# A change to a kernel

A Trainium2 kernel in raw Bass. Each change is traced through the code before it is run; then its result is given, and at the end why.

## The inputs

From the reference program:

~~~python
D_MODEL = 1024
BATCH = 1
SEQ = 256
DEPTH = 2
N_HEADS = 16
HEAD_DIM = D_MODEL // N_HEADS
MOBA_BLOCK = 256
MOBA_TOPK = 3
Q_CHUNK = 32
ROPE_THETA = 10000.0
RWKV_HEAD = 64
RWKV_HEADS = D_MODEL // RWKV_HEAD
DECAY_LORA = 64
AAA_LORA = 64
GATE_LORA = 128
LNX_EPS = 64e-5
D_FF = ((8 * D_MODEL // 3 + 127) // 128) * 128
CONV_WIDTH = 3
N_MIXERS = 2
N_ATTN_LAYERS = (DEPTH + N_MIXERS - 1) // N_MIXERS
N_RWKV_LAYERS = DEPTH // N_MIXERS
RMS_EPS = 1e-6
_first_inputs = first_inputs
_narrow_inputs = first_inputs
CHUNK = 64
Q_BLOCK = 128
D_MIX = D_MODEL
LRU_WIDTH = D_MIX // 2
LRU_BLOCKS = 8
LRU_BLOCK_W = LRU_WIDTH // LRU_BLOCKS
CONV_W = 4
RG_C = 8.0
ATTN_WIDTH = D_MIX - LRU_WIDTH
DIFF_HEADS = 4
DIFF_VDIM = ATTN_WIDTH // DIFF_HEADS
DIFF_DH = DIFF_VDIM // 2
D_IN = 2 * LRU_WIDTH + 3 * ATTN_WIDTH
D_FF_2 = 3 * D_MODEL
N_EXPERTS = 8
TOP_K = 2
N_DENSE = (DEPTH + 1) // 2
N_MOE = DEPTH // 2
EPS = 1e-6
MAX_OFFSET_CHUNKS = 64
_drawn_inputs = setup_inputs
def setup_inputs(seed=0):
    out = dict(first_inputs(seed))
    for name, value in second_inputs(seed + 1).items():
        if name != "x":
            out[name + "_2"] = value
    return out
def setup_inputs(seed=0):
    import zlib
    import numpy as np
    out = dict(_drawn_inputs(seed))
    spreads = {}
    factors = {'ada_b_2': 8.0,
     'ln1_g_2': 8.0,
     'ln2_g_2': 8.0,
     'conv_b_2': 64.0,
     'gate_a_w_2': 64.0,
     'gate_a_b_2': 64.0,
     'gate_x_w_2': 48.984,
     'gate_x_b_2': 64.0,
     'lru_lambda_2': 63.072,
     'lam_q1_2': 8.0,
     'lam_k1_2': 8.0,
     'lam_q2_2': 8.0,
     'lam_k2_2': 8.0,
     'subln_g_2': 8.0,
     'moe_router_2': 3.509,
     'moe_w_gate_2': 3.381,
     'moe_w_up_2': 3.159,
     'moe_w_down_2': 3.151,
     'final_g_2': 8.39,
     'conv_w_2': 8.0}
    for name, (base, spread) in spreads.items():
        noise = np.random.default_rng([zlib.crc32(name.encode()), seed]).standard_normal(out[name].shape)
        drawn = base * np.exp(spread * noise) if base else spread * noise
        out[name] = __import__('jax').numpy.asarray(drawn.astype(out[name].dtype))
    for name, factor in factors.items():
        out[name] = (out[name] * factor).astype(out[name].dtype)
    return out
~~~

## The kernel

This version passes the check below. Parts that the changes do not touch are left out, as marked.

~~~python
from contextlib import ExitStack, contextmanager
import math
import numpy as np
import concourse.bass as bass
from concourse import mybir
# ... lines 6 to 11 stand in the diff
P = 128
T = 256
TT = T // P
D = 1024
KT = D // P
# ... lines 17 to 26 left out
DH = 64
CHUNKS = F2 // 512
EXPERT_BLOCKS = 6 * CHUNKS
CONST = {}
def const_table():
    cols, at = [], 0
    def add(name, a):
        nonlocal at
        CONST[name] = (at, a.shape[1])
        cols.append(a.astype(np.float32))
        at += a.shape[1]
    i = np.arange(P)
    row, col = i[:, None], i[None, :]
    add("ident", np.eye(P))
    add("rms_eps", np.full((P, 1), RMS_EPS))
    inv2 = np.float32(10000.0) ** (-np.arange(0, DH, 2, dtype=np.float32) / np.float32(DH))
    add("inv", np.tile(inv2.astype(np.float32)[:, None], (4, 1)))
    add("ones", np.ones((P, P)))
    rot = np.zeros((P, P))
# ... lines 46 to 49 left out
    inv = (1.0 / (np.float32(10000.0) ** (np.arange(0, DH, 2, dtype=np.float32) / np.float32(DH)))).astype(np.float32)
    ang = (np.arange(T, dtype=np.float32)[:, None] * inv[None, :]).astype(np.float32)
    ang = np.tile(ang.T, (4, 1))
    add("cos", np.cos(ang))
    add("sin", np.sin(ang))
    tri = np.where(col <= row, 0.0, -BIG)
    add("causal", np.concatenate([tri, np.zeros((P, P)), tri], 1))
    add("before", (row < col) * 1.0)
    add("iota", np.tile(col, (P, 1)))
    strict, incl = (row < col) * 1.0, (row <= col) * 1.0
    add("pairmask", np.concatenate([strict, incl, strict, incl], 1))
# ... lines 61 to 66 stand in the diff
def head_table():
    i = np.arange(P)
    pick = np.zeros((P, KT, HEADS))
# ... lines 70 to 72 left out
    spread = np.zeros((P, KT, P))
    spread[:HEADS] = pick.transpose(2, 1, 0)
    return np.ascontiguousarray(np.concatenate([pick.reshape(P, -1), spread.reshape(P, -1)], 1).astype(np.float32))
# ... lines 76 to 78 left out
VECTORS = [
# ... lines 80 to 125 left out
    for n, (name, at, rows, c) in enumerate(order):
# ... lines 127 to 133 left out
    for j, (kind, c, half) in enumerate(order):
# ... lines 135 to 146 left out
def vector_layout(inputs):
    rows = np.concatenate([np.asarray(inputs[name]).reshape(-1, P) for name, n in VECTORS])
# ... lines 149 to 151 left out
        self.sem, self.n = sem, 0
# ... lines 153 to 160 left out
def build(nc, a, out):
    with ExitStack() as ctx:
# ... lines 163 to 171 left out
        def open_joint():
            stack = ExitStack()
# ... lines 174 to 178 left out
        def sb(name, shape, dt=F32, stage=ctx):
            names[name] = names.get(name, 0) + 1
            if names[name] > 1:
                name = f"{name}_{names[name]}"
            return stage.enter_context(nc.sbuf_tensor(name, shape, dt))
        def sem(name):
            return ctx.enter_context(nc.semaphore(name))
        pb = [ctx.enter_context(nc.psum_tensor(f"bank{i}", [P, 512], F32)) for i in range(8)]
# ... lines 187 to 192 left out
        resid = sb("resid", [P, TT, D])
        xn = sb("xn", [P, TT, D])
        AT = sb("AT", [P, KT, T])
        stat = sb("stat", [P, 64])
        def const(name, lo=0, n=None):
            at, width = CONST[name]
            return cst[:, at + lo:at + lo + (width if n is None else n)]
# ... lines 200 to 214 left out
        normed = sem("normed")
# ... lines 216 to 220 left out
        ident = const("ident")
        first, ffn_plan = {}, {}
        moe_first = 0
        for (name, at, rows, c) in dense_order():
# ... lines 225 to 262 left out
        def feed(sp, upto=None):
# ... lines 264 to 304 left out
        class Norm:
# ... lines 306 to 330 left out
            def act_rows(self, act):
# ... lines 332 to 334 left out
                for t in range(TT):
                    bias = const("rms_eps")
                    for h, w in enumerate(self.halves[t]):
# ... lines 338 to 344 left out
                        if two and h == 0:
                            bias = stat[:, 4 + t:5 + t]
                            nc.scalar.activation(bias, stat[:, 2 * t:2 * t + 1], ACT.Identity, scale=1.0 / D,
                                                 bias=const("rms_eps")).then_inc(squares, 1)
# ... lines 349 to 374 left out
            def dve_rows(self, dve):
                for t in range(TT):
# ... lines 377 to 379 left out
                    for w in self.halves[t]:
                        nc.vector.tensor_scalar(xn[:, t, w], resid[:, t, w], root, None, ALU.mult).then_inc(normed, 1)
# ... lines 382 to 405 left out
            def pe(self, pe):
                done = self.normed
                for t in range(TT):
                    for w in self.halves[t]:
                        done += 1
                        pe.wait_ge(normed, done)
# ... lines 412 to 417 left out
        class TwoNorms(Norm):
# ... lines 419 to 428 left out
            def load(self, sp):
                sp.dma_start(self.final[:], a["norm_final"].rearrange("(a d) -> a d", a=1).broadcast_to([P, D])).then_inc(gain_in, 16)
            def added(self, dve, t, h):
# ... lines 432 to 435 left out
                nc.vector.tensor_tensor(xn[:, t, w], resid[:, t, w], self.final[:, w], ALU.mult).then_inc(normed, 1)
            def act_rows(self, act):
# ... lines 438 to 446 left out
                for t in range(TT):
                    for h in range(2):
# ... lines 449 to 457 left out
                        act.wait_ge(normed, self.weighed + 2 * t + h + 1)
                        square(t, h, xn, 10 + 2 * t + h)
                    act.wait_ge(normed, self.weighed + 2 * TT + t + 1)
# ... lines 461 to 467 left out
            def dve_rows(self, dve):
                col = lambda i, t: stat[:, i + t:i + t + 1]
                def first_root(t):
                    dve.wait_ge(rooted, self.rooted + 2 * t + 1)
                    dve_step.link(dve, nc.vector.reciprocal(col(6, t), col(6, t)))
                    nc.vector.scalar_tensor_tensor(col(16, t), col(6, t), 1.0 / D, col(6, t), ALU.mult, ALU.mult).then_inc(normed, 1)
                def second_root(t):
# ... lines 475 to 477 left out
                    for w in self.halves[t]:
                        nc.vector.tensor_scalar(xn[:, t, w], xn[:, t, w], col(18, t), None, ALU.mult).then_inc(normed, 1)
# ... lines 480 to 488 left out
        squares_made, roots_made, normed_made = [0], [0], [0]
# ... lines 490 to 581 left out
        C2 = float(np.round((TWO_PI - C1) * 2 ** 21) / 2 ** 21)
# ... lines 583 to 586 left out
        V = sb("Vr", [P, TT, D], stage=rwkv)
# ... lines 588 to 594 left out
        posb = sb("posb", [P, T], I32, stage=heads_stage)
        posq = sb("posq", [P, TT], I32, stage=heads_stage)
        fl = sb("fl", [P, 4, T], stage=heads_stage)
        cq = sb("cq", [P, TT], stage=heads_stage)
        lams = sb("lams", [P, 4, 2, DH], stage=heads_stage)
        dots = sb("dots", [P, 2, 2], stage=heads_stage)
# ... lines 601 to 607 stand in the diff
            ahead(SPLITS)
            with engine_programs() as block:
# ... lines 610 to 616 stand in the diff
                    sp.dma_start(cst[:, ROPE:], a["consts"][:, ROPE:]).then_inc(cst_rest, 16)
                    feed(sp)
# ... lines 619 to 625 left out
                @block.scalar
                def _(act):
# ... lines 628 to 634 stand in the diff
                @block.tensor
                def _(pe):
# ... lines 637 to 645 left out
        Va = sb("V", [P, TT, D], stage=heads_stage)
# ... lines 647 to 658 left out
        with ExitStack() as stage:
# ... lines 660 to 666 left out
            st = sb("st", [P, 8, 2, 6], stage=stage)
# ... lines 668 to 678 left out
            with engine_programs() as block:
# ... lines 680 to 683 left out
                def _(pe):
                    def score(p):
# ... lines 686 to 688 left out
                        for lo, hi, keys in ((0, P, P), (P, 384, T)):
                            for i in range(2):
                                rows = slice(DH * i, DH * i + DH)
# ... lines 692 to 746 left out
                def _(act):
                    def exps(p):
                        act.wait_ge(maxed, p + 1)
                        for i in range(2):
                            for t, (lo, hi) in enumerate(spans):
                                nc.scalar.activation(S[:, p % 2, i, lo:hi], S[:, p % 2, i, lo:hi], ACT.Exp, scale=sc,
                                                     bias=st[:, p, i, t:t + 1], accum_out=st[:, p, i, 2 + t:3 + t]).then_inc(exped, 1)
# ... lines 754 to 798 left out
                def _(dve):
# ... lines 800 to 863 left out
                    def first_half(p):
# ... lines 865 to 877 left out
                        ts(st[:, p, :, 0:2], st[:, p, :, 0:2], -sc, None, ALU.mult).then_inc(maxed, 1)
# ... lines 879 to 947 left out
        def ffn(name, no, then, norm, conv=None, scale=None, finished=None):
# ... lines 949 to 960 left out
            with ExitStack() as stage:
# ... lines 962 to 971 left out
                with engine_programs() as block:
                    @block.sync
                    def _(sp):
# ... lines 975 to 977 left out
                        sp.dma_start(silu_c[:], a["c_2"].broadcast_to([P, D])).then_inc(c_in, 16)
# ... lines 979 to 1233 left out
        with ExitStack() as stage:
# ... lines 1235 to 1249 left out
            with engine_programs() as block:
# ... lines 1251 to 1368 left out
                def _(act):
                    for c in range(4):
                        at_round(act, numbers[0], c, mix[:, 0])
                    for q in range(12):
# ... lines 1373 to 1394 left out
                        if q == 7:
# ... lines 1396 to 1399 left out
                            nc.scalar.activation(fac[:], fac[:], ACT.Exp, scale=CD).then_inc(exps, 1)
                            act.wait_ge(exps, 1)
# ... lines 1402 to 1408 stand in the diff
        q_done, q_copied, off_done, off_copied = (sem(n) for n in ("q_done", "q_copied", "off_done", "off_copied"))
        solved, handed, o_done, o_read = ([sem(f"{n}{i}") for i in range(2)] for n in ("solved", "handed", "o_done", "o_read"))
        W_TOP, U_TOP, W_LOW, U_LOW = 1, 2, 3, 4
        tok_done, tok_copied, s_done, s_copied = (sem(n) for n in ("tok_done", "tok_copied", "s_done", "s_copied"))
        late_in = sem("late_in")
# ... lines 1414 to 1419 left out
        Y = xn
        with ExitStack() as stage:
            Q32 = 32
            AD = sb("AD", [P, 32, 256], stage=stage)
            XT = sb("XT", [P, 32, DH], stage=stage)
            BE = ring[:].rearrange("p r n -> p (r n)").rearrange("p (h n) -> p h n", h=32)
            cells = lambda z, at: z[:].rearrange("p a b -> p (a b)")[:, 1024 * at:1024 * at + 1024].rearrange("p (a b) -> p a b", b=Q32)
            N, Z, X, Q = cells(AT, 0), cells(AT, 1), cells(xn, 0), cells(xn, 1)
            W, U = (AT[:, 4 * i:4 * i + 4, :].rearrange("p k t -> p (k t)").rearrange("p (a f n) -> p a f n", a=2, f=8) for i in range(2))
# ... lines 1429 to 1449 left out
            def root_of(act, c):
                act.wait_ge(y_var, c + 1)
                nc.scalar.activation(per_head(1, c), per_head(1, c), ACT.Sqrt, scale=1.0 / DH, bias=const("lnx_eps")).then_inc(y_root, 1)
            def bonus_term(dve, c):
                dve.wait_ge(late_in, 32)
# ... lines 1455 to 1473 left out
            with engine_programs() as block:
                @block.sync
                def _(sp):
                    sp.wait_ge(be_done, 8)
                    sp.dma_start(lw, a["rwkv_lnx_w"][0:1, :].broadcast_to([P, D])).then_inc(late_in, 16)
                    sp.dma_start(lb, a["rwkv_lnx_b"][0:1, :].broadcast_to([P, D])).then_inc(late_in, 16)
                    for par in range(2):
                        sp.wait_ge(o_done[par], 1)
                    feed(sp, n0 + 2)
# ... lines 1483 to 1492 stand in the diff
                        for f in range(4 * g, 4 * g + 4):
# ... lines 1494 to 1593 left out
                    for c in range(2):
                        for j in range(16):
                            for p in range(2):
                                rows, below = slice(DH * p, DH * p + 32), slice(DH * p + 32, DH * p + 64)
# ... lines 1598 to 1601 left out
                    for c in range(2):
                        pe.wait_ge(q_copied, c + 1)
                        for j in range(16):
                            for p in range(2):
                                rows, below = slice(DH * p, DH * p + 32), slice(DH * p + 32, DH * p + 64)
# ... lines 1607 to 1661 left out
                def _(act):
# ... lines 1663 to 1698 left out
                    for c in range(2):
                        act.wait_ge(off_done, c + 1)
                        for p in range(2):
                            rows = slice(DH * p, DH * p + 32)
# ... lines 1703 to 1718 left out
                def _(dve):
# ... lines 1720 to 1722 left out
                    for j, i in enumerate(FIRST_BE):
                        dve.wait_ge(be_done, j + 1)
                        for par in range(2):
                            ins = tt(BE[:, be(0, par, 2 * i):be(0, par, 2 * i) + 2, :].rearrange("p h n -> p (h n)"),
                                     pb[2 * i + par][:], const("pairmask"), ALU.mult)
                        ins.then_inc(be_masked, 1)
                    dve.wait_ge(ad_read, 4)
                    dve.wait_ge(bonus_done, 1)
                    for b in range(4):
# ... lines 1732 to 1738 stand in the diff
                        L(tt(o, N[:, w:, j:w].broadcast_to([P, n, w]), Z[:, j:w, 0:w].broadcast_to([P, n, w]), ALU.mult))
                        L(tt(Z[:, w:, 0:w], Z[:, w:, 0:w], o, ALU.subtract))
                    dve.wait_ge(bonus_done, 2)
                    for b in (0, 2):
                        rows = slice(32 * b, 32 * b + 32)
                        ins = nc.vector.transpose(X[rows, :, :].rearrange("p h c -> p c h"), Z[rows, :, :].rearrange("p r c -> p c r"))
# ... lines 1745 to 1748 left out
                    for b in (1, 3, 0, 2):
                        rows, cols = slice(32 * b, 32 * b + 32), slice(32 * (b % 2), 32 * (b % 2) + 32)
                        ins = nc.vector.transpose(XT[rows, :, cols].rearrange("p h r -> p r h"), Z[rows, :, :])
# ... lines 1752 to 1755 left out
                    mask = const("pairmask", 0, 256).rearrange("p (a n) -> p a n", a=1).broadcast_to([P, 4, 256])
                    incl = const("pairmask", C, C).rearrange("p (a n) -> p a n", a=1).broadcast_to([P, 16, C])
# ... lines 1758 to 1797 left out
        with ExitStack() as stage:
# ... lines 1799 to 1802 left out
            with engine_programs() as block:
# ... lines 1804 to 1833 left out
                def _(pe):
                    for par in range(2):
                        pe.wait_ge(o_read[par], 2)
                    for t in range(TT):
                        pe.wait_ge(y_ready, t + 1)
                        for b in range(4):
                            for i in range(2):
                                f = 2 * b + i
                                ins = nc.tensor.transpose(pb[b][:, i * T + t * P:i * T + (t + 1) * P],
                                                          Y[:, t, f * P:(f + 1) * P], ident)
# ... lines 1844 to 1857 left out
        final_gain = sb("norm_final", [P, D], stage=final_stage)
        norm = TwoNorms(final_gain, gain_of(0, 0), shift(0, 0), turns=4, then=first["win0"], look=2)
# ... lines 1860 to 1866 stand in the diff
        lru_conv = sem("lru_conv")
        lru_gate = sem("lru_gate")
# ... lines 1869 to 1877 left out
        def mixer(l, no, then, norm):
# ... lines 1879 to 1882 left out
            with ExitStack() as stage:
                QK = sb(f"QK{l}", [P, 8, T], stage=stage)
                V = sb(f"V{l}", [P, TT, 512], stage=stage)
                xp = sb(f"xp{l}", [P, 4, T + 3], stage=stage)
# ... lines 1887 to 1890 left out
                e2, th = (xn[:, i, :].rearrange("p (f t) -> p f t", f=4) for i in range(2))
# ... lines 1892 to 1895 left out
                S = AT[:].rearrange("p k t -> p (k t)").rearrange("p (h c n) -> p h c n", h=2, c=2)
                st = sb(f"st{l}", [P, 4, 2, 3, TT], stage=stage)
# ... lines 1898 to 1905 left out
                with engine_programs() as block:
# ... lines 1907 to 1909 left out
                    @block.gpsimd
                    def _(pool):
# ... lines 1912 to 1920 stand in the diff
                                               a[name][l, par::2].rearrange("n h k -> h n k")).then_inc(lru_in, 16)
                    @block.tensor
                    def _(pe):
# ... lines 1924 to 1930 left out
                        def rotation(b):
# ... lines 1932 to 1934 left out
                            nc.tensor.matmul(pb[2][:], const("rot"), raw[:, b % 2, :], start=True, stop=True).then_inc(rot2, 1)
# ... lines 1936 to 1948 left out
                        def score(h):
# ... lines 1950 to 1952 left out
                            for t in range(TT):
                                for c in range(2):
                                    rows = slice(DH * c, DH * c + DH)
# ... lines 1956 to 2024 left out
                    def _(act):
# ... lines 2026 to 2041 left out
                        def exps(h):
                            act.wait_ge(d_maxed, 4 * l + h + 1)
                            for c in range(2):
                                for t in range(TT):
                                    w = slice(t * T, (t + 1) * T)
                                    nc.scalar.activation(S[:, h % 2, c, w], S[:, h % 2, c, w], ACT.Exp, scale=sc,
                                                         bias=st[:, h, c, 0, t:t + 1],
                                                         accum_out=st[:, h, c, 1, t:t + 1]).then_inc(d_exped, 1)
# ... lines 2050 to 2099 left out
                        nc.scalar.activation(ov[:], ov[:], ACT.Sqrt, scale=1.0 / P, bias=const("rms_eps")).then_inc(o_root, 1)
# ... lines 2101 to 2105 left out
                    def _(dve):
# ... lines 2107 to 2113 left out
                        def with_sin(b):
                            dve.wait_ge(rot2, 4 * l + b + 1)
                            L(nc.vector.tensor_tensor(three(rs[:, b % 2, :]), three(pb[2][:]), sin, ALU.mult))
                            to = (0, 4, 2, 6)[b]
                            nc.vector.tensor_tensor(QK[:, to:to + 2, :].rearrange("p f t -> p (f t)"), rc[:, b % 2, :],
# ... lines 2119 to 2125 stand in the diff
                            for ft in range(4):
                                w = v("conv_w_2", (l * 4 + 3 - i) * 4 + ft)
                                src, dst = xp[:, ft, 3 - i:3 - i + T], xc[:, ft, :]
# ... lines 2129 to 2136 left out
                        def first_half(h):
# ... lines 2138 to 2151 left out
                            nc.vector.tensor_scalar(st[:, h, :, 0, :], st[:, h, :, 0, :], -sc, None, ALU.mult).then_inc(d_maxed, 1)
# ... lines 2153 to 2213 left out
                        for c in range(2):
                            w = slice(2 * c, 2 * c + 2)
                            nc.vector.tensor_tensor(AT[:, w, :], xc[:, w, :], yr[:, w, :], ALU.mult).then_inc(at_ready[c], 1)
# ... lines 2217 to 2226 left out
                        for b in range(2):
                            nc.vector.tensor_scalar(AT[:, 4 + 2 * b:6 + 2 * b, :].rearrange("p f t -> p (f t)"), pb[b][:],
# ... lines 2229 to 2238 left out
        norm = Norm(gain_of(1, 0), shift(1, 0), turns=6, then=first["win1"], look=2)
        ffn(2, no, first["win1"], norm, scale=gates[0][:, 1, :], finished=1)
# ... lines 2241 to 2247 stand in the diff
        slot_no = sb("slot_no", [P, 2, TT, EXPERTS])
# ... lines 2249 to 2254 stand in the diff
            lg = sb("lg", [P, TT, E], stage=stage)
            w3 = [sb(f"w3_{i}", [P, TT, E], stage=stage) for i in range(6)]
            m = sb("m", [P, 8, TT], stage=stage)
            cn = sb("cn", [P, 4, E], stage=stage)
# ... lines 2259 to 2268 left out
            with engine_programs() as block:
                @block.sync
# ... lines 2271 to 2276 stand in the diff
                    pool.memset(yacc[:], 0.0).then_inc(m_y, 4)
                @block.tensor
                def _(pe):
                    pe.wait_ge(columns, 8)
                    pe.wait_ge(late_in, 48)
                    for t in range(TT):
                        for k in range(KT):
                            ins = nc.tensor.matmul(pb[0][:, t * E:(t + 1) * E], AT[:, k, t * P:(t + 1) * P], router[:, k, :],
# ... lines 2285 to 2288 left out
                    nc.tensor.matmul(pb[1][:, 0:E], const("before"), sel[:, 0, :], start=True, stop=True)
                    nc.tensor.matmul(pb[1][:, E:2 * E], const("before"), sel[:, 1, :], start=True, stop=False)
                    nc.tensor.matmul(pb[1][:, E:2 * E], const("ones"), sel[:, 0, :], start=False, stop=True)
                    nc.tensor.matmul(pb[1][:, 2 * E:3 * E], const("ones"), sel[:, 0, :], start=True, stop=False)
                    nc.tensor.matmul(pb[1][:, 2 * E:3 * E], const("ones"), sel[:, 1, :], start=False, stop=True).then_inc(routed, 1)
# ... lines 2294 to 2300 left out
                def _(dve):
# ... lines 2302 to 2327 left out
                    L(ts(w3[4][:].rearrange("p t e -> p (t e)"), pb[1][:, 0:TT * E], 1.0, None, ALU.add))
# ... lines 2329 to 2331 left out
                    L(ts(cn[:, 0, :], pb[1][:, 2 * E:3 * E], float(P), None, ALU.is_gt))
                    L(nc.vector.tensor_tensor_scan(cn[:, 1, :], const("ones", 0, E), cn[:, 0, :], 0.0, ALU.mult, ALU.add))
                    L(tt(cn[:, 2, :], cn[:, 1, :], cn[:, 0, :], ALU.subtract))
                    dve_step.mark(nc.vector.tensor_copy(info[0:1, 0:E], cn[0:1, 0, :]))
                    dve_step.mark(nc.vector.tensor_copy(info[0:1, E:2 * E], cn[0:1, 2, :]))
                    dve_step.mark(nc.vector.tensor_copy(info[0:1, 2 * E:3 * E], cn[0:1, 1, :]))
# ... lines 2338 to 2343 stand in the diff
            sg = sb("msg", [P, 2, 512], stage=stage)
            hh = sb("mhh", [P, 2, 512], stage=stage)
            xp = [sb(z, [P, KT, P], F32R, stage) for z in ("xg_hi", "xg_lo")]
            hT = [sb(z, [P, 2, 512], F32R, stage) for z in ("hT_hi", "hT_lo")]
            oe = [sb(z, [P, D], F32R, stage) for z in ("moe_hi", "moe_lo")]
            first_use = {key: j for j, key in enumerate(order)}
            CH = CHUNKS
# ... lines 2351 to 2359 left out
            def gather(pe, n):
                pe.wait_ge(m_sel, n + 1)
                for b in range(2):
                    for k in range(4):
                        f = 4 * b + k
# ... lines 2365 to 2370 stand in the diff
                    pe.wait_ge(m_oe, s * 2 + 2)
                for b in range(2):
                    if t:
                        pe.wait_ge(m_y, s * 4 + (5 + b))
                    nc.tensor.matmul(pb[6 + b][:], ST[:, t * P:(t + 1) * P], oe[0][:, b * 512:(b + 1) * 512],
                                     start=True, stop=False)
                    nc.tensor.matmul(pb[6 + b][:], ST[:, t * P:(t + 1) * P], oe[1][:, b * 512:(b + 1) * 512],
                                     start=False, stop=True).then_inc(m_sc, 1)
            def pe_pass(pe, e, n, second, span, kind):
                if kind == "extra":
                    gather(pe, n)
                pe.wait_ge(m_xlo, n + 1)
                def up(name, c, bank):
                    for half in range(2):
                        arrival(pe, n, (name, c, half))
                        slot = slot_of[name, c, half]
                        for k in range(4):
                            for x, w in PARTS:
                                ins = nc.tensor.matmul(bank[:], xp[x][:, 4 * half + k, :], split[w][:, slot, k * 512:(k + 1) * 512],
                                                       start=(half == 0 and k == 0 and w + x == 0),
                                                       stop=(half == 1 and k == 3 and x == 1))
                        ins.then_inc(used, 1)
                for i in range(CH + 1):
# ... lines 2394 to 2399 stand in the diff
                    if i:
                        c = i - 1
                        pe.wait_ge(m_h, n * CH + i)
                        if c == 1:
                            pe.wait_ge(m_gtc, n + 1)
                        for q in range(4):
                            ins = nc.tensor.transpose(pb[4 + c % 2][:, q * P:(q + 1) * P], hh[:, c % 2, q * P:(q + 1) * P], ident)
                        ins.then_inc(m_t, 1)
                    if i < CH:
                        if i >= 2:
                            pe.wait_ge(m_h, n * CH + (i - 1))
                        up("up", i, pb[2 + i % 2])
                    if i == 0:
                        if kind != "extra":
                            scatter(pe, n, 1)
# ... lines 2415 to 2422 stand in the diff
                        pe.wait_ge(m_hlo, n * CH + i)
                        for half in range(2):
                            arrival(pe, n, ("down", c, half))
                            slot = slot_of["down", c, half]
                            for f in range(2):
                                q = 2 * half + f
                                for x, w in PARTS:
                                    for b in range(2):
                                        ins = nc.tensor.matmul(pb[6 + b][:], hT[x][:, c % 2, q * P:(q + 1) * P],
                                                               split[w][:, slot, f * D + b * 512:f * D + (b + 1) * 512],
                                                               start=(c == 0 and q == 0 and w + x == 0),
                                                               stop=(c == CH - 1 and q == 3 and x == 1))
                            ins.then_inc(used, 1)
                if kind != "main":
# ... lines 2437 to 2444 left out
            def act_gathered(act, n):
                act.wait_ge(m_gath, n * 2 + 1)
# ... lines 2447 to 2451 left out
                nc.scalar.copy(xp[0][:], xg[:]).then_inc(m_xhi, 1)
            def act_pass(act, e, n, second, span, kind):
# ... lines 2454 to 2457 left out
                for i in range(CH + 1):
                    if i < CH:
                        hi_to(first_use["gate", i, 1] + 3)
                        act.wait_ge(used, after(n, ("gate", i, 1)))
                        if i >= 2:
                            act.wait_ge(m_h, n * CH + (i - 1))
                        nc.scalar.activation(sg[:, i % 2, :], pb[i % 2][:], ACT.Silu).then_inc(m_sg, 1)
                    if i:
                        c = i - 1
                        act.wait_ge(m_t, n * CH + i)
# ... lines 2468 to 2472 left out
                    if i == 0:
                        act.wait_ge(m_gt, n + 1)
                        nc.scalar.copy(ST[:], pb[5][:, 0:T]).then_inc(m_gtc, 1)
# ... lines 2476 to 2481 left out
                act.wait_ge(used, after(n, ("down", CH - 1, 1)))
                act.wait_ge(m_sc, n * 4 + 4)
                for b in range(2):
                    nc.scalar.copy(oe[0][:, b * 512:(b + 1) * 512], pb[6 + b][:]).then_inc(m_oh, 1)
                hi_to(span[1])
            def select(dve, e, n, second):
# ... lines 2488 to 2490 left out
                ins.then_inc(m_sel, 1)
            def dve_gathered(dve, n):
                dve.wait_ge(m_gath, n * 2 + 2)
# ... lines 2494 to 2497 left out
                dve.wait_ge(m_xhi, n + 1)
                nc.vector.tensor_tensor(xp[1][:], xg[:], xp[0][:].bitcast(F32), ALU.subtract).then_inc(m_xlo, 1)
# ... lines 2500 to 2506 left out
            def keep_gate(dve, e, s):
                if s is not None:
                    dve.wait_ge(m_y, s * 4 + 8)
                nc.vector.tensor_copy(gcol[:], gate_w[:, :, bass.ds(e, 1)]).then_inc(m_gc, 1)
            def dve_pass(dve, e, n, second, span, kind):
                lo_to = up_to(moe_lo, dve, n, span)
                if kind == "extra":
# ... lines 2514 to 2516 left out
                for i in range(CH + 1):
                    if i < CH:
                        lo_to(first_use["gate", i, 1] + 3)
                    if i == 0 and kind != "extra":
                        dve.wait_ge(m_gc, n + 1)
                        add_results(dve, n, 0)
                    if i:
                        c = i - 1
                        dve.wait_ge(m_ht, n * CH + i)
                        nc.vector.tensor_tensor(hT[1][:, c % 2, :], pb[4 + c % 2][:], hT[0][:, c % 2, :].bitcast(F32),
                                                ALU.subtract).then_inc(m_hlo, 1)
                    if i < CH:
                        lo_to(first_use["up", i, 1] + 3)
                        dve.wait_ge(m_sg, n * CH + (i + 1))
                        dve.wait_ge(used, after(n, ("up", i, 1)))
# ... lines 2532 to 2537 stand in the diff
                        keep_gate(dve, e, n)
                    if i == 2 and kind == "main":
                        dve.wait_ge(m_gt, n + 1)
                        select(dve, e + 1, n + 1, False)
                    if 0 < i < CH:
                        lo_to(first_use["down", i - 1, 1] + 3)
                lo_to(first_use["down", CH - 1, 1] + 2)
                if kind == "main":
                    dve_gathered(dve, n + 1)
                lo_to(first_use["down", CH - 1, 1] + 3)
                dve.wait_ge(used, after(n, ("down", CH - 1, 1)))
                for b in range(2):
                    w = slice(b * 512, (b + 1) * 512)
                    dve.wait_ge(m_oh, n * 2 + (b + 1))
                    nc.vector.tensor_tensor(oe[1][:, w], pb[6 + b][:], oe[0][:, w].bitcast(F32), ALU.subtract).then_inc(m_oe, 1)
                lo_to(span[1])
                if kind != "main":
                    dve.wait_ge(m_gc, n + 2)
                    add_results(dve, n + 1, 0)
                    add_results(dve, n + 1, 1)
            def second_passes(eng, one_pass):
                total = eng.value_load(info[0:1, 3 * E - 1:3 * E], min_val=0, max_val=E)
                with eng.If(total > 0):
                    with eng.Fori(0, E) as e:
                        over = eng.value_load(info[0:1, bass.ds(e, 1)], min_val=0, max_val=1)
                        with eng.If(over > 0):
                            rank = eng.value_load(info[0:1, bass.ds(e + E, 1)], min_val=0, max_val=E - 1)
                            one_pass(eng, e, rank + E, True, (0, EXPERT_BLOCKS), "extra")
            def sp_second(sp, e, n, second, span, kind):
                for j in range(EXPERT_BLOCKS):
                    load(sp, e, n, j)
            with engine_programs() as block:
                @block.sync
                def _(sp):
                    with sp.Fori(0, E - 1) as e:
# ... lines 2573 to 2579 left out
                    for j in range(RING, EXPERT_BLOCKS):
                        load(sp, E - 1, E - 1, j)
                    second_passes(sp, sp_second)
                @block.gpsimd
# ... lines 2584 to 2590 stand in the diff
                    one_pass(eng, E - 1, E - 1, False, (SPLITS, EXPERT_BLOCKS), "last")
                    second_passes(eng, one_pass)
# ... lines 2593 to 2599 stand in the diff
                    act_gathered(act, 0)
                    all_passes(act, act_pass)
# ... lines 2602 to 2609 left out
            gain = sb("final_gain", [P, D], stage=stage)
            with engine_programs() as block:
                @block.sync
                def _(sp):
                    sp.dma_start(gain[:], a["final_g_2"].rearrange("(a d) -> a d", a=1).broadcast_to([P, D])).then_inc(gain_in, 16)
                    for t in range(TT):
                        sp.wait_ge(normed, normed_made[0] + t + 1)
                        sp.dma_start(out[0, t * P:(t + 1) * P, :], resid[:, t, :]).then_inc(late_in, 16)
                    sp.wait_ge(late_in, 80)
                @block.scalar
                def _(act):
                    nc.scalar.activation(stat[:, 8:9], const("rms_eps"), ACT.Sqrt)
                    for t in range(TT):
                        act.wait_ge(summed, sums[0] + t + 1)
                        nc.scalar.activation(xn[:, t, :], resid[:, t, :], ACT.Square, accum_out=stat[:, t:t + 1]).then_inc(squares, 1)
                        act.wait_ge(squares, squares_made[0] + t + 1)
                        nc.scalar.activation(stat[:, t:t + 1], stat[:, t:t + 1], ACT.Sqrt, scale=1.0 / D,
                                             bias=const("rms_eps")).then_inc(rooted, 1)
                @block.vector
                def _(dve):
                    for t in range(TT):
                        dve_step.link(dve, nc.vector.tensor_tensor(yacc[:, t, :], yacc[:, t, :], gates[1][:, 1, :], ALU.mult))
                        nc.vector.tensor_tensor(resid[:, t, :], resid[:, t, :], yacc[:, t, :], ALU.add).then_inc(summed, 1)
                    dve.wait_ge(gain_in, 32)
                    for t in range(TT):
                        dve.wait_ge(rooted, roots_made[0] + t + 1)
                        dve_step.link(dve, nc.vector.reciprocal(stat[:, t:t + 1], stat[:, t:t + 1]))
                        nc.vector.scalar_tensor_tensor(resid[:, t, :], resid[:, t, :], stat[:, t:t + 1], gain[:],
                                                       ALU.mult, ALU.mult).then_inc(normed, 1)
_OUT = (1, T, D)
# ... lines 2640 to 2655 left out
~~~

## The check

Each version is built for the chip and then run in the instruction-level simulator with its race detector on. The run must end, and the outputs must be finite and agree with the reference within bounds. A version can fail by a data race, a semaphore race, a deadlock, NaN or inf, wrong values, a read of memory that it has not written, or a refusal by the build. The simulator fills memory that was never written with NaN and refuses most reads of bytes that still belong to an earlier tile.

## Change 1, to the kernel above

~~~diff
--- before.py
+++ after.py
@@ -6,6 +6,7 @@
 F32 = mybir.dt.float32
 F32R = mybir.dt.float32r
 I32 = mybir.dt.int32
+U32 = mybir.dt.uint32
 ALU = mybir.AluOpType
 ACT = mybir.ActivationFunctionType
 AX = mybir.AxisListType.X
@@ -61,6 +62,7 @@
     add("headones", (row // DH == col // DH) * 1.0)
     add("headsel", np.stack([i < DH, i >= DH], 1) * 1.0)
     add("lnx_eps", np.full((P, 1), LNX_EPS))
+    add("token", np.stack([i, i + P], 1))
     add("iota8", np.tile(np.arange(8)[None], (P, 2)))
     return np.ascontiguousarray(np.concatenate(cols, 1))
 CONSTS = const_table()
@@ -601,7 +603,7 @@
         sp8 = sb("sp8", [P, 6, 8], stage=heads_stage)
         stages = open_joint()
         with ExitStack() as stage:
-            x_in = sem("x_in")
+            rows_moved = sem("rows_moved")
             early_in = sem("early_in")
             norm = Norm(lambda f: v("norm_mix", f), turns=0, then=0, look=1, joined=False)
             no = norm.no
@@ -610,7 +612,7 @@
                 @block.sync
                 def _(sp):
                     sp.dma_start(cst[:, 0:EARLY], a["consts"][:, 0:EARLY]).then_inc(early_in, 16)
-                    sp.dma_start(resid[:], a["x"][0].rearrange("(t p) d -> p t d", p=P)).then_inc(x_in, 16)
+                    sp.dma_start(resid[:], a["x"][0].rearrange("(t p) d -> p t d", p=P)).then_inc(rows_moved, 16)
                     feed(sp, 3)
                     sp.dma_start(cst[:, EARLY:ROPE], a["consts"][:, EARLY:ROPE]).then_inc(cst_in, 16)
                     feed(sp, 5)
@@ -628,7 +630,7 @@
                     act.dma_start(vec[:], a["vectors"]).then_inc(setup_in, 16)
                     act.wait_ge(early_in, 16)
                     nc.scalar.activation(stat[:, 8:9], const("rms_eps"), ACT.Sqrt)
-                    act.wait_ge(x_in, 16)
+                    act.wait_ge(rows_moved, 16)
                     norm.act_rows(act)
                     act.wait_ge(setup_in, 16)
                     norm.act_columns(act)
@@ -1402,7 +1404,7 @@
                             nc.scalar.activation(Ls, Ls, ACT.Exp, scale=-CD).then_inc(exps, 1)
                     round_to(act, n0)
         ad_done, ad_read, be_done, be_read, be_masked = (sem(n) for n in ("ad_done", "ad_read", "be_done", "be_read", "be_masked"))
-        inv_clear = sem("inv_clear")
+        cleared = sem("cleared")
         bonus_out = sem("bonus_out")
         x_ready = sem("x_ready")
         xt_ready = sem("xt_ready")
@@ -1483,10 +1485,10 @@
                 @block.gpsimd
                 def _(pool):
                     pool.wait_ge(bonus_done, 1)
-                    pool.memset(Z.rearrange("p a b -> p (a b)"), 0.0).then_inc(inv_clear, 1)
-                    pool.wait_ge(inv_clear, 1)
-                    pool.memset(AT[:].rearrange("p a b -> p (a b)")[:, 1024:2048:33], 1.0).then_inc(inv_clear, 1)
-                    pool.memset(XT[:], 0.0).then_inc(inv_clear, 1)
+                    pool.memset(Z.rearrange("p a b -> p (a b)"), 0.0).then_inc(cleared, 1)
+                    pool.wait_ge(cleared, 1)
+                    pool.memset(AT[:].rearrange("p a b -> p (a b)")[:, 1024:2048:33], 1.0).then_inc(cleared, 1)
+                    pool.memset(XT[:], 0.0).then_inc(cleared, 1)
                 @block.tensor
                 def _(pe):
                     def four_products(c, g, part, base):
@@ -1732,7 +1734,7 @@
                         rows = slice(32 * b, 32 * b + 32)
                         dve_step.mark(nc.vector.transpose(N[rows, :, :], AD[rows, :, 32 * b:32 * b + 32].rearrange("p h j -> p j h")))
                     dve_step.wait(dve)
-                    dve.wait_ge(inv_clear, 3)
+                    dve.wait_ge(cleared, 3)
                     for j in range(31):
                         n, w = 31 - j, j + 1
                         o = outer[:, 0:n * w].rearrange("p (a b) -> p a b", a=n)
@@ -1860,7 +1862,6 @@
         ffn(1, no, first["win0"], norm, conv=1, finished=0)
         final_stage.close()
         lru_in = sem("lru_in")
-        pads_clear = sem("pads_clear")
         win_read = sem("win_read")
         rot2 = sem("rot2")
         rotated2 = sem("rotated2")
@@ -1912,9 +1913,9 @@
                         pool.wait_ge(summed, begun)
                         for b in bd:
                             ins = pool.memset(b[:], 0.0)
-                            ins.then_inc(pads_clear, 1)
-                        pool.memset(xp[:, :, 0:3], 0.0).then_inc(pads_clear, 1)
-                        pool.wait_ge(pads_clear, 3 * l + 3)
+                            ins.then_inc(cleared, 1)
+                        pool.memset(xp[:, :, 0:3], 0.0).then_inc(cleared, 1)
+                        pool.wait_ge(cleared, 3 * l + 6)
                         for b, name in zip(bd, ("gate_a_w_2", "gate_x_w_2")):
                             for par in range(2):
                                 pool.dma_start(b[DH * par:DH * par + DH, :, DH * par:DH * par + DH],
@@ -2119,7 +2120,7 @@
                                                     rs[:, b % 2, :], ALU.add).then_inc(rotated2, 1)
                         def conv(i):
                             if i == 0:
-                                dve.wait_ge(pads_clear, 3 * l + 3)
+                                dve.wait_ge(cleared, 3 * l + 6)
                                 dve.wait_ge(win_read, 10 * l + X1 + 1)
                             else:
                                 dve_step.wait(dve)
@@ -2241,7 +2242,7 @@
         mixer(1, norm.no, moe_first - 2, lambda: Norm(gain_of(1, 1), shift(1, 1), turns=7, parts=False))
         m_sel, m_gath, m_xg, m_gt, m_gtc, m_sg, m_h = (sem("m_" + n) for n in ("sel", "gath", "xg", "gt", "gtc", "sg", "h"))
         m_t, m_ht, m_oe, m_sc, m_y = (sem("m_" + n) for n in ("t", "ht", "oe", "sc", "y"))
-        m_xhi, m_xlo, m_hlo, m_oh, m_gc, m_st = (sem("m_" + n) for n in ("xhi", "xlo", "hlo", "oh", "gc", "st"))
+        m_xhi, m_xlo, m_hlo, m_oh, m_gc = (sem("m_" + n) for n in ("xhi", "xlo", "hlo", "oh", "gc"))
         routed = sem("routed")
         r_exp = sem("r_exp")
         r_top = sem("r_top")
@@ -2249,6 +2250,10 @@
         gate_w = sb("gate_w", [P, TT, EXPERTS])
         info = sb("info", [1, 3 * EXPERTS], I32)
         yacc = sb("yacc", [P, TT, D])
+        rows_at = sb("rows_at", [P, 1], I32)
+        kept_rows = nc.dram_tensor("kept_rows", (T, D), F32).ap()
+        row_found, rows_in = sem("row_found"), sem("rows_in")
+        row_read = sem("row_read")
         E = EXPERTS
         with ExitStack() as stage:
             router = sb("router", [P, KT, E], stage=stage)
@@ -2271,6 +2276,9 @@
                 def _(sp):
                     sp.wait_ge(summed, sums[0])
                     sp.dma_start(router[:], a["moe_router_2"][0].rearrange("(k p) n -> p k n", p=P)).then_inc(late_in, 16)
+                    sp.wait_ge(normed, normed_made[0])
+                    for t in range(TT):
+                        sp.dma_start(kept_rows[t * P:(t + 1) * P, :], xn[:, t, :]).then_inc(rows_moved, 16)
                 @block.gpsimd
                 def _(pool):
                     pool.wait_ge(summed, sums[0])
@@ -2338,6 +2346,7 @@
         close_joint(stages)
         with ExitStack() as stage:
             xg = sb("xg", [P, KT, P], stage=stage)
+            rows = sb("rows", [P, D], stage=stage)
             Sel = sb("Sel", [P, TT, P], stage=stage)
             ST = sb("ST", [P, T], F32R, stage)
             gcol = sb("gcol", [P, TT, 1], stage=stage)
@@ -2365,6 +2374,19 @@
                         for t in range(TT):
                             ins = nc.tensor.matmul(pb[2 * b][:, k * P:(k + 1) * P], xn[:, t, f * P:(f + 1) * P], Sel[:, t, :],
                                                    start=(t == 0), stop=(t == 1))
+                    ins.then_inc(m_gath, 1)
+            def find_rows(pe, n):
+                pe.wait_ge(m_sel, n + 1)
+                pe.wait_ge(m_sg, n * CH - (CH - 3))
+                for t in range(TT):
+                    ins = nc.tensor.matmul(pb[0][:, 0:1], Sel[:, t, :], const("token", t, 1), start=(t == 0), stop=(t == 1))
+                ins.then_inc(row_found, 1)
+            def turn_rows(pe, n):
+                pe.wait_ge(rows_in, n * 16)
+                for b in range(2):
+                    for k in range(4):
+                        f = 4 * b + k
+                        ins = nc.tensor.transpose(pb[2 * b][:, k * P:(k + 1) * P], rows[:, f * P:(f + 1) * P], ident)
                     ins.then_inc(m_gath, 1)
             def scatter(pe, s, t):
                 if t == 0:
@@ -2394,6 +2416,8 @@
                     if i < CH:
                         if i >= 2:
                             pe.wait_ge(m_sg, n * CH + (i - 1))
+                        if i == 4 and kind == "main":
+                            pe.wait_ge(row_read, n + 1)
                         up("gate", i, pb[i % 2])
                     if i == 0 and kind != "extra":
                         scatter(pe, n, 0)
@@ -2415,8 +2439,10 @@
                         for t in range(TT):
                             ins = nc.tensor.transpose(pb[5][:, t * P:(t + 1) * P], Sel[:, t, :], ident)
                         ins.then_inc(m_gt, 1)
+                    if i == 3 and kind == "main":
+                        find_rows(pe, n + 1)
                     if i == CH and kind == "main":
-                        gather(pe, n + 1)
+                        turn_rows(pe, n + 1)
                     if i:
                         if c == 0:
                             pe.wait_ge(m_y, n * 4 + 8)
@@ -2532,6 +2558,9 @@
                         if i >= 2:
                             dve.wait_ge(m_t, n * CH + (i - 1))
                         nc.vector.tensor_tensor(hh[:, i % 2, :], sg[:, i % 2, :], pb[2 + i % 2][:], ALU.mult).then_inc(m_h, 1)
+                    if i == 3 and kind == "main":
+                        dve.wait_ge(row_found, n + 1)
+                        nc.vector.tensor_copy(rows_at[:], pb[0][:, 0:1]).then_inc(row_read, 1)
                     if i == 0 and kind != "extra":
                         add_results(dve, n, 1)
                     if i == 0:
@@ -2584,7 +2613,11 @@
                 def _(pool):
                     for z in oe:
                         pool.memset(z[:].bitcast(F32), 0.0).then_inc(m_oe, 1)
-                    pool.memset(ST[:].bitcast(F32), 0.0).then_inc(m_st, 1)
+                    pool.memset(ST[:].bitcast(F32), 0.0).then_inc(cleared, 1)
+                    pool.wait_ge(rows_moved, 48)
+                    for e in range(E - 1):
+                        pool.wait_ge(row_read, e + 1)
+                        pool.indirect_dma_start(rows[:], None, kept_rows, bass.IndirectOffsetOnAxis(ap=rows_at[:].bitcast(U32), axis=0)).then_inc(rows_in, 16)
                 def all_passes(eng, one_pass):
                     with eng.Fori(0, E - 1) as e:
                         one_pass(eng, e, e, False, (SPLITS, EXPERT_BLOCKS + SPLITS), "main")
@@ -2593,7 +2626,7 @@
                 @block.tensor
                 def _(pe):
                     gather(pe, 0)
-                    pe.wait_ge(m_st, 1)
+                    pe.wait_ge(cleared, 10)
                     all_passes(pe, pe_pass)
                 @block.scalar
                 def _(act):
~~~

### Trace

1. Hunks in order.
 - `U32` is defined.
 - Constant `token`, `[128, 2]`, is added before `iota8`.
 - `x_in` becomes `rows_moved` (declaration, x load, ScalarE wait).
 - `inv_clear` becomes `cleared` (declaration, three Pool increments, Pool wait for 1, VectorE wait for 3).
 - `pads_clear` goes; the mixer increments `cleared` and waits for `3 * l + 6` (Pool and VectorE).
 - `m_st` goes.
 - New: `rows_at` `[128,1]` I32, DRAM `kept_rows` `[256,1024]`, semaphores `row_found`, `rows_in`, `row_read`.
 - Sync stores `xn` into `kept_rows`.
 - New SBUF `rows` `[128,1024]`.
 - New `find_rows` (bank 0, column 0) and `turn_rows` (banks 0 and 2).
 - PE waits on `row_read` before gate 4, calls `find_rows` at i = 3, and `turn_rows` replaces `gather` at i = CH.
 - VectorE copies bank 0 to `rows_at` at i = 3.
 - Pool increments `cleared` for ST, waits `rows_moved` 48, and runs seven indirect DMAs.
 - PE waits `cleared` 10.

2. `cleared` by count. The RWKV stage gives Z 1, then the strided AT memset and XT: 3, and VectorE waits 3. Mixer 0: `bd` is zipped with two names, so two memsets plus `xp` give 6, and the wait is 3·0+6 = 6. Mixer 1 gives 9, wait 9. ST gives 10, and PE waits 10. The totals agree.
 Could a later increment satisfy an earlier wait? All are Pool's. Mixer Pool work starts behind `pool.wait_ge(summed, begun)`. In the MoE, Pool first passes `pool.wait_ge(summed, sums[0])`, after mixer 1's residual, which depends on its conv. The wait for 3 precedes the whole RWKV output. Closed.

3. `rows_moved`: the x load gives 16, and ScalarE waits 16. The two stores bring it to 48, and Pool waits exactly 48. The Trainium skill warns that two DMAs sharing a semaphore make intermediate values meaningless; here, of the two stores, only the full total is read. The stores follow `sp.wait_ge(normed, normed_made[0])`, far behind the x wait by data dependence. Closed.

4. Is `normed_made[0]` the right number at the store? Its update is in omitted lines. The passing final stage waits for `normed_made[0] + t + 1` to mean its own first writes, and no `Norm` is created in the printed lines between the router stage and there. The printed number is therefore the count after the `turns=7` norm. The router load is issued before this wait, so the router does not hang on it. The next write of `xn` is the final `Square`, behind `summed` and hence behind the MoE passes; those needed `rows_in`, which needed 48. No race on `xn`.

5. `token`: `i` is still `np.arange(P)`, since `headsel` stacks it the same way, so the stack is `[128, 2]` with columns p and p+128. `kept_rows[t * P:(t + 1) * P]` receives `xn[:, t, :]`, so row t·128+p matches. The constant's load belongs to the early-stage DMAs; the exact piece and its wait lie partly in omitted lines, but `find_rows` runs behind VectorE work that uses the neighbouring `iota8` columns or later ones.

6. CH = 3072/512 = 6. `find_rows(pe, n + 1)` in pass n waits `m_sel` ≥ n+2. VectorE's `select(dve, e + 1, n + 1, False)` is at its i = 2, before its i = 3, so it is not behind anything PE holds back. The second wait is `(n+1)*6 - 3` = 6n+3: gates 0, 1, 2 consumed.
 Pass 0 gives 3; pass 3 gives 21; pass 6 gives 39. Gate 2 was the last use of bank 0, and gate 3 sits in bank 1. Bank 0 is then free of ScalarE reads. `start=(t == 0)` clears bits of a bank with no open group. Closed.

7. Can gate 4 collide with the VectorE read of bank 0? PE at i = 4 executes `pe.wait_ge(row_read, n + 1)` before `up("gate", 4, ...)`, and VectorE increments `row_read` on the copy itself. Between these, PE works in banks 6 and 7 only (down, c = 2). No bank conflict.

8. Cycle check at i = 3. VectorE produces hT low for c = 2, then hh 3 (needs up 3 and `m_sg` 6n+4), then waits `row_found` n+1. PE has issued gate 3 and up 3 before `find_rows`, whose waits are `m_sel` (VectorE i = 2) and `m_sg` 6n+3 (gate 2). The down step after `find_rows` needs `m_hlo` 6n+3, already given at VectorE's i = 3 before the new wait. PE's gate 4 needs `row_read`, which needs only `row_found`. No cycle.

9. Index content. Each occupied column of `Sel` names one token if `Sel` is 0/1; its writing lines are left out, but the old gather produced copies of `xn` with it and the weight travels separately in `gcol`, so 0/1 fits. Sums to 255 in fp32 are exact and the I32 copy converts them. An empty slot yields 0, a valid row: the slot then holds row 0 instead of zeros. Does that leak? Scatter multiplies by `ST`, the transpose of `Sel`, whose row for an empty slot is zero, and the values are finite. No effect.

10. Pool loop: seven trips, e = 0..6, waiting `row_read` 1..7. VectorE increments once per main pass, and the loop `Fori(0, E - 1)` has seven. Each indirect DMA adds 16, and `turn_rows(pe, n + 1)` waits 16(n+1): 16, 64 at n = 3, 112 at the end. The issue is on Pool, which the Trainium skill assigns to indirect DMA; neither operand is PSUM.

11. Reuse of `rows`: DMA e+1 follows `row_read` e+2, which follows `row_found` from PE in pass e+1, issued after the `turn_rows` transposes of pass e. The Trainium skill states that matmuls complete in program order on TensorE, so those reads ended. Reuse of `rows_at`: the next VectorE write is behind that same `row_found`, and PE had already waited for the preceding DMA's full `rows_in`. Both are ordered.

12. `turn_rows` writes banks 0 and 2 without the old `m_sel` wait. At i = 6 PE has passed `m_h` ≥ 6n+6, so hh 4 and 5 are done: up 4 (bank 2) is read, and silu 4 (bank 0) preceded hh 4. Layout: transposing `rows[:, f*P...]` gives features by slots, the shape of the old product. `ins.then_inc(m_gath, 1)` sits in the loop over b, two per pass as before: 2 from `gather(pe, 0)`, then 4, up to 16. `act_gathered` and `dve_gathered` waits still fit. Extra passes still use `gather` on intact `xn`.

13. Sel is now read at i = 3; VectorE waits for `row_found` there, and the next main-pass select waits for `m_gt` in the following pass, after `find_rows` in PE order. No write-after-read fault.

14. Memory and names. `rows` adds 4096 bytes per partition, `rows_at` and `token` a few; the total cannot be formed from what is printed. Tiles after `rows` shift up 4 KiB; Pool's early memsets of `oe` and `ST` move further from the small router tiles at the base. The name `rows` is reused as a local slice inside other functions only; `turn_rows` and the Pool program read the build-level tensor. Semaphores rise by one net: three added, `pads_clear` and `m_st` gone.

15. Nothing found fails on the printed lines. The riskiest new access is bank 0 at i = 3, held by `pe.wait_ge(m_sg, n * CH - (CH - 3))` in front and `pe.wait_ge(row_read, n + 1)` behind. What remains is the uncounted 4 KiB and the builder's treatment of the indirect operand. The forecast is a pass.

Verdict before the run: it passes the check (chance of passing: 77 in 100).

### Result

The version passed the check. It also gave the right result on a Trainium2 chip.

## Why change 1 passed

A near version failed with a semaphore race:

~~~text
SemaphoreRace: PE (I-12727) waits for semaphore $202 late_in >= 48, which can be met by SP (I-12715) (incremented it to 48) and also by SP (I-12718) (incremented it to 80): on hardware the wait may pass after either.
~~~

From that version to this one:

~~~diff
--- before.py
+++ after.py
@@ -604,5 +604,5 @@
         stages = open_joint()
         with ExitStack() as stage:
-            x_in = sem("x_in")
+            rows_moved = sem("rows_moved")
             early_in = sem("early_in")
             norm = Norm(lambda f: v("norm_mix", f), turns=0, then=0, look=1, joined=False)
@@ -613,5 +613,5 @@
                 def _(sp):
                     sp.dma_start(cst[:, 0:EARLY], a["consts"][:, 0:EARLY]).then_inc(early_in, 16)
-                    sp.dma_start(resid[:], a["x"][0].rearrange("(t p) d -> p t d", p=P)).then_inc(x_in, 16)
+                    sp.dma_start(resid[:], a["x"][0].rearrange("(t p) d -> p t d", p=P)).then_inc(rows_moved, 16)
                     feed(sp, 3)
                     sp.dma_start(cst[:, EARLY:ROPE], a["consts"][:, EARLY:ROPE]).then_inc(cst_in, 16)
@@ -631,5 +631,5 @@
                     act.wait_ge(early_in, 16)
                     nc.scalar.activation(stat[:, 8:9], const("rms_eps"), ACT.Sqrt)
-                    act.wait_ge(x_in, 16)
+                    act.wait_ge(rows_moved, 16)
                     norm.act_rows(act)
                     act.wait_ge(setup_in, 16)
@@ -2279,5 +2279,5 @@
                     sp.wait_ge(normed, normed_made[0])
                     for t in range(TT):
-                        sp.dma_start(kept_rows[t * P:(t + 1) * P, :], xn[:, t, :]).then_inc(late_in, 16)
+                        sp.dma_start(kept_rows[t * P:(t + 1) * P, :], xn[:, t, :]).then_inc(rows_moved, 16)
                 @block.gpsimd
                 def _(pool):
@@ -2615,5 +2615,5 @@
                         pool.memset(z[:].bitcast(F32), 0.0).then_inc(m_oe, 1)
                     pool.memset(ST[:].bitcast(F32), 0.0).then_inc(cleared, 1)
-                    pool.wait_ge(late_in, 80)
+                    pool.wait_ge(rows_moved, 48)
                     for e in range(E - 1):
                         pool.wait_ge(row_read, e + 1)
@@ -2649,5 +2649,5 @@
                         sp.wait_ge(normed, normed_made[0] + t + 1)
                         sp.dma_start(out[0, t * P:(t + 1) * P, :], resid[:, t, :]).then_inc(late_in, 16)
-                    sp.wait_ge(late_in, 112)
+                    sp.wait_ge(late_in, 80)
                 @block.scalar
                 def _(act):
~~~

The easiest place to break is the completion count of the two stores into `kept_rows`. In the near version they incremented `late_in`. PE waits `pe.wait_ge(late_in, 48)` for the router, and the same sync program goes on to the stores behind only `sp.wait_ge(normed, normed_made[0])`. Nothing printed makes SP wait until PE has passed 48, or until the router load has landed, so increments of the two stores could meet the wait in place of the router load's. The message names that: PE (I-12727), met by SP (I-12715) or SP (I-12718). The rule, from the message: a wait must not be meetable by a later increment that nothing orders behind it or behind the increments that it counts.

This version counts the stores on `rows_moved`. Its earlier wait, `act.wait_ge(rows_moved, 16)`, precedes `norm.act_rows(act)`, on which all later data depends. The `normed` wait therefore puts both stores behind it. The other wait, `pool.wait_ge(rows_moved, 48)`, needs the full 16 + 32, and nothing printed increments further. The Trainium skill's DMA page warns about DMAs in flight sharing a semaphore; of the two stores only the full total is read here. `late_in` stays at 48 until the output stores, and `sp.wait_ge(late_in, 80)` covers 48 + 32.

The trace in hindsight. The forecast was right. Step 3 decided it: it set `rows_moved` 16 against 48 and found the stores behind the first wait by data dependence. Step 2 did the same for `cleared`, with 3, 6, 9 and 10.

Step 14 is false where it says "reused as a local slice inside other functions only": `for (name, at, rows, c) in dense_order():` binds `rows` in `build` itself, though before the new tensor.

These counts agree with the code: 6n+3, 16 to 112, `m_gath` to 16. Step 5's load of `token`, step 6's `F2`, step 9's 0/1 `Sel` and step 14's space rested on left-out lines. The passing run settles the space and the acceptance of the indirect operand; the chip run gave the right result too.

To carry over. When new DMAs are counted on an existing semaphore, check that every earlier wait on it is passed, or that the increments it counts have landed, by a dependence, before they can increment; having the right final total is not enough.
